# A change to a kernel

A Trainium2 kernel in raw Bass. Each change is traced through the code before it is run; then its result is given, and at the end why.

## The inputs

From the reference program:

~~~python
D_MODEL = 1024
BATCH = 1
SEQ = 256
DEPTH = 1
D_RNN = 1024
RNN_BLOCKS = 16
RNN_BLOCK = D_RNN // RNN_BLOCKS
CONV_W = 4
RGLRU_C = 8.0
N_HEADS = 8
HEAD_DIM = 64
V_DIM = 2 * HEAD_DIM
ATT_QK = N_HEADS * 2 * HEAD_DIM
ATT_V = N_HEADS * V_DIM
Q_BLOCK = 128
N_BRANCH = 2
D_IN = 2 * D_RNN + 2 * ATT_QK + ATT_V + N_BRANCH * D_MODEL
NUM_BUCKETS = 32
MAX_EXACT = NUM_BUCKETS // 2
MAX_DISTANCE = 128
N_EXPERTS = 32
TOP_K = 4
D_FF = D_MODEL
SWIGLU_LIMIT = 7.0
SWIGLU_ALPHA = 1.702
MOE_BLOCK = 128
EPS = 1e-6
NEG_INF = -1e30
kernel_name = 'hybrid_rglru_diffattn_moe_block'
_drawn_inputs = setup_inputs
def setup_inputs(seed: int = 0) -> dict:
    key = jax.random.key(seed)
    ks = jax.random.split(key, 32)
    L = DEPTH
    def nrm(k, shape, scale):
        return jax.random.normal(k, shape, jnp.float32) * scale
    a0 = jax.random.uniform(ks[9], (L, D_RNN), jnp.float32, 0.9, 0.999)
    return {
        'x': nrm(ks[0], (BATCH, SEQ, D_MODEL), 1.0),
        'norm_mix_g': 1.0 + nrm(ks[1], (L, D_MODEL), 0.05),
        'w_in': nrm(ks[2], (L, D_MODEL, D_IN), D_MODEL ** -0.5),
        'conv_w': nrm(ks[3], (L, CONV_W, D_RNN), CONV_W ** -0.5),
        'conv_b': nrm(ks[4], (L, D_RNN), 0.02),
        'w_rg_a': nrm(ks[5], (L, RNN_BLOCKS, RNN_BLOCK, RNN_BLOCK), RNN_BLOCK ** -0.5),
        'b_rg_a': nrm(ks[6], (L, RNN_BLOCKS, RNN_BLOCK), 0.02),
        'w_rg_x': nrm(ks[7], (L, RNN_BLOCKS, RNN_BLOCK, RNN_BLOCK), RNN_BLOCK ** -0.5),
        'b_rg_x': nrm(ks[8], (L, RNN_BLOCKS, RNN_BLOCK), 0.02),
        'lru_lambda': jnp.log(a0) - jnp.log1p(-a0),
        'diff_lambda_q1': nrm(ks[10], (L, HEAD_DIM), 0.1),
        'diff_lambda_k1': nrm(ks[11], (L, HEAD_DIM), 0.1),
        'diff_lambda_q2': nrm(ks[12], (L, HEAD_DIM), 0.1),
        'diff_lambda_k2': nrm(ks[13], (L, HEAD_DIM), 0.1),
        'subln_g': 1.0 + nrm(ks[14], (L, V_DIM), 0.05),
        'rel_bias_table': nrm(ks[15], (NUM_BUCKETS, N_HEADS), 0.3),
        'w_proj_rnn': nrm(ks[16], (L, D_RNN, D_MODEL), D_RNN ** -0.5),
        'w_proj_att': nrm(ks[17], (L, ATT_V, D_MODEL), ATT_V ** -0.5),
        'w_out': nrm(ks[18], (L, D_MODEL, D_MODEL), D_MODEL ** -0.5),
        'norm_ffn_g': 1.0 + nrm(ks[19], (L, D_MODEL), 0.05),
        'w_router': nrm(ks[20], (L, D_MODEL, N_EXPERTS), D_MODEL ** -0.5),
        'b_router': nrm(ks[21], (L, N_EXPERTS), 0.01),
        'w_gate_e': nrm(ks[22], (L, N_EXPERTS, D_MODEL, D_FF), D_MODEL ** -0.5),
        'b_gate_e': nrm(ks[23], (L, N_EXPERTS, D_FF), 0.02),
        'w_up_e': nrm(ks[24], (L, N_EXPERTS, D_MODEL, D_FF), D_MODEL ** -0.5),
        'b_up_e': nrm(ks[25], (L, N_EXPERTS, D_FF), 0.02),
        'w_down_e': nrm(ks[26], (L, N_EXPERTS, D_FF, D_MODEL), D_FF ** -0.5),
        'b_down_e': nrm(ks[27], (L, N_EXPERTS, D_MODEL), 0.02),
        'norm_final_g': 1.0 + nrm(ks[28], (D_MODEL,), 0.05),
    }
def setup_inputs(seed=0):
    import zlib
    import numpy as np
    out = dict(_drawn_inputs(seed))
    spreads = {}
    factors = {'b_rg_a': 20.541,
     'b_rg_x': 14.037,
     'diff_lambda_q1': 4.374,
     'b_gate_e': 6.717,
     'b_up_e': 8.0,
     'b_down_e': 6.354,
     'b_router': 2.73}
    for name, (base, spread) in spreads.items():
        noise = np.random.default_rng([zlib.crc32(name.encode()), seed]).standard_normal(out[name].shape)
        drawn = base * np.exp(spread * noise) if base else spread * noise
        out[name] = __import__('jax').numpy.asarray(drawn.astype(out[name].dtype))
    for name, factor in factors.items():
        out[name] = (out[name] * factor).astype(out[name].dtype)
    return out
~~~

## The kernel

This version passes the check below. Parts that the changes do not touch are left out, as marked.

~~~python
import math
from contextlib import ExitStack
import numpy as np
import concourse.bass as bass
from concourse import mybir
F32 = mybir.dt.float32
I32 = mybir.dt.int32
ALU = mybir.AluOpType
ACT = mybir.ActivationFunctionType
AX_X = mybir.AxisListType.X
P = 128
D = 1024
KC = D // P
T = 256
TT = T // P
H = 8
HD = 64
VD = 128
RB = 64
NBUCKET = 32
NE = 32
TOPK = 4
JB = 64
JOBS = 50
MORE = JOBS - NE
CH = 512
NQ = 4
DIFFS = 384
EPS = 1e-6
NEG = -1e30
LIMIT = 7.0
SWIGLU_ALPHA = 1.702
RGLRU_C = 8.0
LAM_INIT = 0.8 - 0.6 * math.exp(-0.3 * 0)
GELU_A = 0.044715
GELU_B = math.sqrt(2.0 / math.pi)
V_CONVW, V_CONVB, V_BA, V_BX, V_LAM, V_SUB = 0, 32, 40, 48, 56, 64
NV = 65
MIX = ["xr", "v", "q", "k", "gr", "g0", "g1"]
COLUMN = {"xr": 0, "gr": D, "q": 2 * D, "k": 3 * D, "v": 4 * D, "g0": 5 * D, "g1": 6 * D}
STREAM = [(m, c) for m in MIX + ["prnn", "patt", "out"] for c in range(D // CH)]
UNITS = ([(m, c, b) for m, c in STREAM if m != "out" for b in range(2)]
         + [("out", c, t) for t in range(TT) for c in range(D // CH)])
def unit(name, n=0):
    return [i for i, (m, _, _) in enumerate(UNITS) if m == name][n]
def units_through(i):
    return max(u for u, (m, c, _) in enumerate(UNITS) if (m, c) == STREAM[i]) + 1
def bucket_onehot():
    out = np.zeros((NBUCKET + 1, DIFFS), np.float32)
    half = NBUCKET // 2
    for m in range(DIFFS):
        n = T - 1 - m
        if n < 0:
            b = NBUCKET
        elif n < half:
            b = n
        else:
            b = min(half + int(math.log(n / half) / math.log(128 / half) * half), NBUCKET - 1)
        out[b, m] = 1.0
    return out
SIGNALS = """gain_loaded gain_turned gain_ready x_loaded_0 x_loaded_1 vectors_loaded
block_diagonals_cleared block_diagonals_loaded onehot_loaded
rel_loaded lambda_vectors_loaded bias_vector_stored bias_tile_loaded router_loaded ffn_norm_loaded
final_norm_loaded
bias_rows_loaded x_again_loaded out_stored
identity_ready constants_ready query_zeros_ready bias_rows_cleared gates_turned_cleared
down_biases_cleared job_tiles_cleared
x_squared x_ms x_std x_normed vectors_turned vectors_ready norm_turned norm_low_ready norm_high_ready
bias_vector_done bias_vector_ready lambda_sums_ready lambda_exps_ready softplus_in
softplus_exp softplus_ready conv_ready gates_done gates_out decay_ready multiplier_in
multiplier_ready scan_ready gelu_square gelu_in gelu_tanh rnn_ready
scores_done scores_ready exps_done weights_ready weights_turned weights_out head_done head_out
heads_squared heads_summed heads_ms heads_std att_ready merged mixed
unit_done unit_out projection_out
mixed_squared mixed_gained mixed_ms mixed_std mixed_inverse ffn_low ffn_high ffn_turned ffn_low_out ffn_high_out
logits_turned logits_biased logits_done top_ready route_exps mask_ready mask_turned weight_ready
weight_turned weight_out slots_ready slot_columns_done slot_columns_ready overflow_ready ends_done
jobs_ready late_columns_done job_table_ready
result_ready result_squared result_gained result_ms result_std result_inverse fin_low fin_high""".split()
JOB_SIGNALS = """selection gathered gather_out gather_turned input expert_onehot gate_done gate_clamped
sigmoid gate_ready up_done up_clamped activation weighted_selection scatter_turned scatter_ready
activation_turned activation_out down_done output_half_out output_out scattered_first scattered""".split()
def hybrid_block(nc, A, out):
    with ExitStack() as ctx:
        def sb(name, shape, dt=F32):
            return ctx.enter_context(nc.sbuf_tensor(name, shape, dt))
        def sem(name):
            return ctx.enter_context(nc.semaphore(name))
        WG = sb("w_gate_sb", [P, KC, D])
        WU = sb("w_up_sb", [P, KC, D])
        WD = sb("w_down_sb", [P, KC, D])
        wst = WD[:, :, :].rearrange("p a n -> p (a n)").rearrange("p (s k n) -> p s k n", s=2, k=KC)
        arena = sb("arena", [P, 12, 2048])
        def tile(n, a=KC, off=0, size=2048):
            return arena[:, n, off:off + size].rearrange("p (a b) -> p a b", a=a)
        hT = tile(0)
        hn = tile(1, TT)
        oT = tile(1)
        xrT = tile(2)
        xcT = tile(3)
        rT = tile(4)
        iT = tile(5)
        yrT = tile(6)
        onehot = arena[0:NBUCKET + 1, 6, 0:DIFFS]
        bias_vec = arena[0:H, 6, DIFFS:2 * DIFFS]
        blkd = tile(7, 16)
        qz = [tile(7), tile(8)]
        osq = tile(7)
        orr = tile(8)
        kT = tile(9)
        yaT = tile(9)
        vS = tile(10, TT)
        x2 = tile(10, TT)
        tb = tile(11)
        WG_ODD = arena[:, 0:4, :].rearrange("p a n -> p (a n)").rearrange("p (k n) -> p k n", k=KC)
        scat = arena[:, 4, 0:512].rearrange("p (h t n) -> p h t n", h=2, t=TT)
        sel = tile(4, TT, 512, TT * JB)
        selw = tile(4, TT, 640, TT * 2 * JB)
        ohb = arena[:, 4, 896:896 + JB]
        jcol = tile(4, TT, 1024, TT * JOBS)
        gcol = tile(4, TT, 1024 + TT * JOBS, TT * JOBS)
        ohj = arena[:, 4, 1280:1280 + JOBS]
        junk = arena[:, 4, 1408:1408 + CH]
        gfrow = arena[:, 5, 0:D]
        brow = arena[:, 6, :].rearrange("p (m n) -> p m n", m=2)
        h2 = tile(7, TT)
        hfT = tile(8)
        xg = arena[:, 8, 0:512]
        xgT = [tile(8, 4, 512, 512), tile(5, 4, D, 512)]
        gm, uc = arena[:, 8, 1024:1536], arena[:, 8, 1536:2048]
        g2row = arena[:, 9, 0:D]
        bdrow = arena[:, 9, D:2 * D]
        sg, av = arena[:, 11, 0:512], arena[:, 11, 512:1024]
        avT = tile(11, 4, 1024, 512)
        ys = [arena[:, 11, 1536:2048], arena[:, 5, 1536:2048]]
        def rt(off, *shape):
            ap = arena[:, 11, off:off + math.prod(shape)]
            return ap.rearrange("p (a b) -> p a b", a=shape[0]) if len(shape) == 2 else ap
# ... lines 139 to 148 left out
        under = arena[0:1, 11, 1840:1840 + MORE // 2]
        ident = sb("ident", [P, P])
        ones = sb("ones", [P, T])
        iota_slot = sb("iota_slot", [P, 2 * JB])
# ... lines 153 to 159 left out
        sp = sb("sp", [P, 8, KC])
        wr = sb("wr", [P, KC, NE])
        brt = sb("brt", [NE, 1])
        rel = sb("rel", [NBUCKET + 1, H])
        lamv = sb("lamv", [P, 4, HD])
        lam = sb("lam", [P, 8])
        small = sb("small", [P, TT, 8])
        sc = sb("sc", [P, 2, 768])
        wm = sb("wm", [P, 384])
        wT = sb("wT", [P, 384])
        st = sb("st", [P, 2, 12])
        jobi = sb("jobi", [1, 64], I32)
        bank = [ctx.enter_context(nc.psum_tensor(f"bank{i}", [P, 512], F32)) for i in range(8)]
        def halves(ps):
            return ps[:, :].rearrange("p (a b) -> p a b", a=2)
        def quarters(ps):
            return ps[:, :].rearrange("p (a b) -> p a b", a=4)
        head_size = P * (DIFFS + 1)
        scratch = nc.dram_tensor("bias_scratch", (H, head_size), F32, kind="Internal").ap()
        s = {n: sem(n) for n in SIGNALS}
        job = {n: sem(f"job_{n}") for n in JOB_SIGNALS}
        chunk_loaded = [sem("chunk_loaded_0"), sem("chunk_loaded_1")]
        loaded = {m: [sem(f"{m}_loaded_{q}") for q in range(NQ)] for m in ("gate", "gate_odd", "up", "down")}
        used = {m: sem(f"{m}_used") for m in ("gate", "up", "down")}
        dve_order = sem("dve_order")
        W_EXP = {"gate": (A["w_gate_e"], WG), "gate_odd": (A["w_gate_e"], WG_ODD), "up": (A["w_up_e"], WU), "down": (A["w_down_e"], WD)}
        def broadcast(a, shape):
            return bass.AP(a.tensor, a.offset, [[0, P], [1, shape]])
        block = ctx.enter_context(nc.Block())
        @block.sync
        def _(eng):
# ... lines 191 to 193 left out
            def chunk(i):
                m, c = STREAM[i]
                if m in COLUMN:
                    w, col = A["w_in"][0], COLUMN[m] + c * CH
                else:
                    w, col = A[{"prnn": "w_proj_rnn", "patt": "w_proj_att", "out": "w_out"}[m]][0], c * CH
                if i >= 2:
                    eng.wait_ge(s["unit_done"], units_through(i - 2))
                eng.dma_start(wst[:, i % 2], w[:, col:col + CH].rearrange("(k p) n -> p k n", p=P)
                              ).then_inc(chunk_loaded[i % 2], 16)
# ... lines 204 to 215 left out
            for n, name in enumerate(["diff_lambda_q1", "diff_lambda_k1", "diff_lambda_q2", "diff_lambda_k2"]):
                eng.dma_start(lamv[:, n, :], broadcast(A[name], HD)).then_inc(s["lambda_vectors_loaded"], 16)
            eng.wait_ge(s["block_diagonals_cleared"], 1)
            for g, name in enumerate(["w_rg_a", "w_rg_x"]):
# ... lines 220 to 232 left out
            back = bass.AP(scratch.tensor, scratch.offset + P - 1, [[DIFFS, P], [head_size, H], [1, T]])
            eng.dma_start(tb[:, :, :], back).then_inc(s["bias_tile_loaded"], 16)
            def expert_load(m, q, expert):
                w, place = W_EXP[m]
                rows = D // NQ
                src = w[0][expert, q * rows:(q + 1) * rows, :].rearrange("a (k p) n -> p (a k) n", p=P)
                eng.dma_start(place[:, q * KC // NQ:(q + 1) * KC // NQ, :], src).then_inc(loaded[m][q], 16)
            first_late = STREAM.index(("gr", 0))
            for i in range(3, len(STREAM)):
# ... lines 242 to 250 left out
                if i == STREAM.index(("prnn", 1)):
                    eng.wait_ge(s["head_done"], H)
                    for t in range(TT):
                        eng.dma_start(x2[:, t, :], A["x"][0, t * P:(t + 1) * P, :]).then_inc(s["x_again_loaded"], 16)
            eng.wait_ge(s["bias_rows_cleared"], 1)
            eng.dma_start(brow[0:NE, 0, :], A["b_gate_e"][0]).then_inc(s["bias_rows_loaded"], 16)
            eng.dma_start(brow[0:NE, 1, :], A["b_up_e"][0]).then_inc(s["bias_rows_loaded"], 16)
# ... lines 258 to 266 left out
            def expert_of(n):
                e = eng.value_load(jobi[0:1, n:n + 1] if isinstance(n, int) else jobi[0:1, bass.ds(n, 1)], min_val=0, max_val=NE - 1)
                return bass.ds(e, 1)
            def matrix(place, m, expert, n, extra=0):
                for q in range(NQ):
                    if m == "down" and q == NQ - 1:
                        eng.wait_ge(job["down_done"], n + (extra + 1))
                    else:
                        signals = NQ - 1 if m == "down" else NQ
                        eng.wait_ge(used[m], n * signals + (extra * signals + q + 1))
                    expert_load(place, q, expert)
# ... lines 278 to 294 left out
            for t in range(TT):
                for half, ready in enumerate((s["fin_low"], s["fin_high"])):
                    eng.wait_ge(ready, t + 1)
                    eng.dma_start(out[0, t * P:(t + 1) * P, half * CH:(half + 1) * CH],
                                  h2[:, t, half * CH:(half + 1) * CH]).then_inc(s["out_stored"], 16)
            eng.wait_ge(s["out_stored"], 16 * 2 * TT)
        @block.gpsimd
        def _(eng):
            eng.memset(ident[:, :], 0.0).then_inc(s["identity_ready"], 1)
            eng.wait_ge(s["identity_ready"], 1)
            eng.affine_select(out=ident[:, :], in_=ident[:, :], compare_op=ALU.not_equal, fill=1.0, base=0,
                              pattern=[[-1, P]], channel_multiplier=1).then_inc(s["identity_ready"], 1)
            eng.wait_ge(s["identity_ready"], 2)
            eng.memset(rel[NBUCKET:NBUCKET + 1, :], NEG).then_inc(s["constants_ready"], 1)
            eng.wait_ge(s["constants_ready"], 1)
            eng.memset(blkd[:, :, :], 0.0).then_inc(s["block_diagonals_cleared"], 1)
            eng.wait_ge(s["block_diagonals_cleared"], 1)
            eng.memset(ones[:, :], 1.0).then_inc(s["constants_ready"], 1)
            eng.wait_ge(s["constants_ready"], 2)
            eng.iota(iota_slot[:, :].rearrange("p (a b) -> p a b", a=2), [[0, 2], [1, JB]], base=1,
                     channel_multiplier=0, allow_small_or_imprecise_dtypes=True).then_inc(s["constants_ready"], 1)
            eng.wait_ge(s["constants_ready"], 3)
            eng.iota(iota_job[:, :], [[1, JOBS]], base=0, channel_multiplier=0,
                     allow_small_or_imprecise_dtypes=True).then_inc(s["constants_ready"], 1)
            eng.wait_ge(s["constants_ready"], 4)
            eng.iota(ecol[:, :], [[1, 1]], base=0, channel_multiplier=1,
                     allow_small_or_imprecise_dtypes=True).then_inc(s["constants_ready"], 1)
            eng.wait_ge(s["constants_ready"], 5)
            eng.memset(tri[:, :], 1.0).then_inc(s["constants_ready"], 1)
            eng.wait_ge(s["constants_ready"], 6)
            eng.affine_select(out=tri[:, :], in_=tri[:, :], compare_op=ALU.is_ge, fill=0.0, base=0,
                              pattern=[[1, NE]], channel_multiplier=-1).then_inc(s["constants_ready"], 1)
            eng.wait_ge(s["constants_ready"], 7)
            eng.wait_ge(s["gates_done"], KC)
            eng.memset(qz[0][HD:P, :, :], 0.0).then_inc(s["query_zeros_ready"], 1)
            eng.wait_ge(s["query_zeros_ready"], 1)
            eng.memset(qz[1][0:HD, :, :], 0.0).then_inc(s["query_zeros_ready"], 1)
            eng.wait_ge(s["scores_ready"], H)
            eng.memset(gateT, 0.0).then_inc(s["gates_turned_cleared"], 1)
            eng.wait_ge(s["gates_turned_cleared"], 1)
            eng.wait_ge(s["unit_done"], unit("prnn", 3) + 1)
            eng.memset(brow[:, :, :], 0.0).then_inc(s["bias_rows_cleared"], 1)
            eng.wait_ge(s["bias_rows_cleared"], 1)
            eng.wait_ge(s["unit_done"], unit("patt", 3) + 1)
            eng.memset(bdrow, 0.0).then_inc(s["down_biases_cleared"], 1)
            eng.wait_ge(s["down_biases_cleared"], 1)
            eng.wait_ge(s["merged"], 4)
            eng.memset(ohj, 0.0).then_inc(s["job_tiles_cleared"], 1)
        @block.scalar
        def _(eng):
            for t in range(TT):
                eng.wait_ge(s[f"x_loaded_{t}"], 16)
                eng.activation(tile(2 + t)[:, 0:4, :].rearrange("p a b -> p (a b)"), hn[:, t, :], ACT.Square,
                               scale=D ** -0.5, accum_out=small[:, t, 0:1]).then_inc(s["x_squared"], 1)
                eng.wait_ge(s["x_ms"], t + 1)
                eng.activation(small[:, t, 3:4], small[:, t, 2:3], ACT.Sqrt).then_inc(s["x_std"], 1)
            eng.wait_ge(s["gain_ready"], 1)
            for t in range(TT):
                eng.wait_ge(s["norm_turned"], 2 * t + 1)
                for c in range(KC // 2):
                    eng.activation(hT[:, c, t * P:(t + 1) * P], bank[2 + 2 * t][:, c * P:(c + 1) * P],
                                   ACT.Copy, scale=gainT[:, c:c + 1]
                                   ).then_inc(s["norm_low_ready"], 1)
            eng.wait_ge(s["softplus_in"], 1)
            eng.activation(sp[:, 1, :], sp[:, 0, :], ACT.Exp, scale=-1.0).then_inc(s["softplus_exp"], 1)
            eng.wait_ge(s["lambda_sums_ready"], 2)
            eng.activation(lam[:, 2:4], lam[:, 0:2], ACT.Exp).then_inc(s["lambda_exps_ready"], 1)
            def unit_out(u):
                m, c, b = UNITS[u]
                ps = bank[u % 2]
                f = 4 * c + 2 * b
                eng.wait_ge(s["unit_done"], u + 1)
                if m == "v":
                    ins = eng.activation(vS[:, b, c * CH:(c + 1) * CH], ps[:, :], ACT.Copy)
                elif m == "q":
                    eng.wait_ge(s["query_zeros_ready"], 2)
                    eng.activation(qz[0][0:HD, f:f + 2, :], halves(ps)[0:HD], ACT.Copy, scale=HD ** -0.5)
                    ins = eng.activation(qz[1][HD:P, f:f + 2, :], halves(ps)[HD:P], ACT.Copy, scale=HD ** -0.5)
                elif m in ("g0", "g1"):
                    ins = eng.activation((iT if m == "g0" else rT)[:, f:f + 2, :], halves(ps), ACT.Tanh, scale=0.5)
                else:
                    if m == "gr":
                        eng.wait_ge(s["scan_ready"], 1)
                    ins = eng.activation({"xr": xrT, "k": kT, "gr": xrT}[m][:, f:f + 2, :], halves(ps), ACT.Copy)
                ins.then_inc(s["unit_out"], 1)
            for u in range(unit("xr"), unit("v", 3) + 1):
                unit_out(u)
            eng.wait_ge(s["vectors_ready"], 1)
            for n in range(KC):
                eng.wait_ge(s["gates_done"], n + 1)
                for b in range(2):
                    g, c = n // 4, 2 * (n % 4) + b
# ... lines 387 to 395 left out
            for c in range(KC):
                eng.activation(xrT[:, c, :], rT[:, c, :], ACT.Exp, scale=sp[:, 4, c:c + 1]
                               ).then_inc(s["decay_ready"], 1)
            unit_out(unit("k"))
            eng.wait_ge(s["bias_tile_loaded"], 16)
            for c in range(KC):
                eng.activation(yrT[:, c, :], rT[:, c, :], ACT.Tanh, scale=sp[:, 5, c:c + 1]
                               ).then_inc(s["decay_ready"], 1)
            for n in range(1, 4):
                unit_out(unit("k", n))
            eng.wait_ge(s["multiplier_in"], 1)
            eng.activation(rT[:, :, :], rT[:, :, :], ACT.Sqrt).then_inc(s["multiplier_ready"], 1)
            def exps(h):
                b = h % 2
                eng.wait_ge(s["scores_ready"], h + 1)
                for n, (o, w) in enumerate(((0, 256), (256, 256), (512, 128), (640, 128))):
                    eng.activation(sc[:, b, o:o + w], sc[:, b, o:o + w], ACT.Exp, bias=st[:, b, n:n + 1],
                                   accum_out=st[:, b, 4 + n:5 + n]).then_inc(s["exps_done"], 1)
            def weights_out(h):
                if h >= 1:
                    eng.wait_ge(s["head_done"], h)
                eng.wait_ge(s["weights_turned"], h + 1)
                eng.activation(wT[:, :], bank[5][:, 0:384], ACT.Copy).then_inc(s["weights_out"], 1)
            def head_out(h):
                eng.wait_ge(s["head_done"], h + 1)
                eng.activation(oT[:, h, :], bank[6][:, 0:T], ACT.Copy
                               ).then_inc(s["head_out"], 1)
            for step in range(12):
                unit_out(unit("gr") + step)
                if step < H:
                    exps(step)
                if 1 <= step <= H:
                    weights_out(step - 1)
                if 2 <= step <= H + 1:
                    head_out(step - 2)
                if step == 4:
                    eng.wait_ge(s["unit_out"], unit("gr", 3) + 1)
                    eng.activation(xcT[:, :, :], xrT[:, :, :], ACT.Square).then_inc(s["gelu_square"], 1)
                if step == 7:
                    eng.wait_ge(s["gelu_in"], 1)
                    eng.activation(xcT[:, :, :], xcT[:, :, :], ACT.Tanh, scale=GELU_B).then_inc(s["gelu_tanh"], 1)
            eng.wait_ge(s["head_out"], H)
            eng.activation(osq[:, :, :], oT[:, :, :], ACT.Square).then_inc(s["heads_squared"], 1)
            eng.wait_ge(s["heads_ms"], 4)
            eng.activation(orr[:, :, :], orr[:, :, :], ACT.Sqrt).then_inc(s["heads_std"], 1)
            def squares(ready, squared, first):
                for n in range(first, first + 2):
                    t, c = divmod(n, 2)
                    eng.wait_ge(ready, n + 1)
                    if n > 0:
                        eng.wait_ge(squared, n)
                    eng.activation(junk, x2[:, t, c * CH:(c + 1) * CH], ACT.Square, scale=D ** -0.5,
                                   accum_out=small[:, t, c:c + 1]).then_inc(squared, 1)
            def norm(t, name, done):
                eng.wait_ge(s[f"{name}_ms"], t + 1)
                eng.activation(small[:, t, 3:4], small[:, t, 2:3], ACT.Sqrt).then_inc(s[f"{name}_std"], 1)
                eng.wait_ge(s[f"{name}_gained"], t + 1)
                eng.wait_ge(s[f"{name}_inverse"], t + 1)
                eng.activation(h2[:, t, CH:D], h2[:, t, CH:D], ACT.Copy, scale=small[:, t, 4:5]).then_inc(done, 1)
            def exps_of_logits(t):
                eng.wait_ge(s["top_ready"], t + 1)
                eng.activation(r_exp[:, t, :], r_log[:, t, :], ACT.Exp, bias=r_nmx[:, t:t + 1]
                               ).then_inc(s["route_exps"], 1)
# ... lines 459 to 469 left out
            eng.activation(st[:, 0, 0:1], ones[:, 0:1], ACT.Sigmoid)
            eng.wait_ge(s["gates_turned_cleared"], 1)
            eng.wait_ge(s["weight_turned"], 1)
            eng.activation(gateT[0:NE, :], bank[1][0:NE, 0:T], ACT.Copy).then_inc(s["weight_out"], 1)
            eng.sem_inc(job["activation_out"], 1)
            eng.sem_inc(job["output_out"], 1)
            eng.wait_ge(job["gathered"], 1)
            eng.activation(xg, bank[2][:, :], ACT.Copy).then_inc(job["gather_out"], 1)
            eng.wait_ge(job["gather_turned"], 1)
            eng.activation(xgT[0], quarters(bank[2]), ACT.Copy).then_inc(job["input"], 1)
            eng.wait_ge(s["job_table_ready"], 1)
            jobs = eng.value_load(jobi[0:1, JOBS:JOBS + 1], min_val=NE, max_val=JOBS - 2)
            def one_job(j, parity):
                eng.wait_ge(job["activation"], j + 1)
                eng.wait_ge(job["gate_clamped"], j + 1)
                eng.activation(sg, gm, ACT.Sigmoid, scale=SWIGLU_ALPHA).then_inc(job["sigmoid"], 1)
                eng.wait_ge(job["gathered"], j + 2)
                eng.activation(xg, bank[2][:, :], ACT.Copy).then_inc(job["gather_out"], 1)
                eng.wait_ge(job["gather_turned"], j + 2)
                eng.activation(xgT[1 - parity], quarters(bank[2]), ACT.Copy).then_inc(job["input"], 1)
                if parity == 0:
                    eng.wait_ge(job["scattered"], j + 1)
                eng.wait_ge(job["scatter_turned"], j + 2)
                turned = bank[3][:, 0:TT * P].rearrange("p (t n) -> p t n", t=TT)
                eng.activation(scat[0:JB, parity], turned[0:JB], ACT.Copy)
                eng.activation(scat[JB:P, 1 - parity], turned[JB:P], ACT.Copy).then_inc(job["scatter_ready"], 1)
                eng.wait_ge(job["activation_turned"], j + 2)
                eng.activation(avT, quarters(bank[1]), ACT.Copy).then_inc(job["activation_out"], 1)
                eng.wait_ge(job["down_done"], j + 1)
                eng.activation(ys[1 - parity][JB:P], bank[3][JB:P, :], ACT.Copy).then_inc(job["output_half_out"], 1)
                eng.activation(ys[parity][0:JB], bank[3][0:JB, :], ACT.Copy).then_inc(job["output_out"], 1)
            with eng.Fori(0, jobs, 2) as j:
                one_job(j, 0)
# ... lines 503 to 508 left out
        def _(eng):
            count = [0]
            def link(ins):
                count[0] += 1
                ins.then_inc(dve_order, 1)
                eng.wait_ge(dve_order, count[0])
# ... lines 515 to 566 left out
                    def tap(w):
                        return pvT[:, V_CONVW + w * KC + c:V_CONVW + w * KC + c + 1]
# ... lines 569 to 578 left out
            eng.wait_ge(s["gates_out"], KC)
            eng.wait_ge(s["gates_done"], KC)
            link(eng.tensor_tensor(iT[:, :, :], iT[:, :, :], xcT[:, :, :], ALU.mult))
            eng.wait_ge(s["decay_ready"], 2 * KC)
            link(eng.tensor_scalar(xcT[:, :, :], yrT[:, :, :], 1.0, None, ALU.add))
            link(eng.reciprocal(xcT[:, :, :], xcT[:, :, :]))
            eng.scalar_tensor_tensor(out=rT[:, :, :], in0=yrT[:, :, :], scalar=2.0, in1=xcT[:, :, :],
                                     op0=ALU.mult, op1=ALU.mult).then_inc(s["multiplier_in"], 1)
            eng.wait_ge(s["multiplier_ready"], 1)
            link(eng.tensor_tensor(iT[:, :, :], iT[:, :, :], rT[:, :, :], ALU.mult))
            for c in range(KC):
                ins = eng.tensor_tensor_scan(yrT[:, c, :], xrT[:, c, :], iT[:, c, :], 0.0, ALU.mult, ALU.add)
            ins.then_inc(s["scan_ready"], 1)
            def scores_in(h):
                b = h % 2
                eng.wait_ge(s["scores_done"], h + 1)
                s1 = sc[:, b, 0:512].rearrange("p (n k) -> p n k", n=2)
                s0 = sc[:, b, 512:768].rearrange("p (n k) -> p n k", n=2)
                ps0 = bank[4][:, 0:T].rearrange("p (n k) -> p n k", n=2)
                if h == 0:
                    eng.wait_ge(s["bias_tile_loaded"], 16)
                link(eng.tensor_tensor(s1, halves(bank[2 + b]), tb[:, h:h + 1, :].to_broadcast([P, 2, T]), ALU.add))
                link(eng.tensor_tensor(s0, ps0, tb[:, h:h + 1, P:T].to_broadcast([P, 2, P]), ALU.add))
                eng.tensor_reduce(st[:, b, 8:10], s1, AX_X, ALU.max)
                link(eng.tensor_reduce(st[:, b, 10:12], s0, AX_X, ALU.max))
                eng.tensor_scalar(st[:, b, 0:4], st[:, b, 8:12], -1.0, None, ALU.mult
                                  ).then_inc(s["scores_ready"], 1)
            def weights_in(h):
                b = h % 2
                eng.wait_ge(s["exps_done"], 4 * (h + 1))
                link(eng.reciprocal(st[:, b, 8:12], st[:, b, 4:8]))
                link(eng.tensor_scalar(st[:, b, 4:8], st[:, b, 8:12], lam[:, 5:6], None, ALU.mult))
                eng.tensor_scalar(sc[:, b, 256:512], sc[:, b, 256:512], st[:, b, 5:6], None, ALU.mult)
                link(eng.tensor_scalar(sc[:, b, 640:768], sc[:, b, 640:768], st[:, b, 7:8], None, ALU.mult))
                if h >= 1:
                    eng.wait_ge(s["weights_turned"], h)
                eng.scalar_tensor_tensor(out=wm[:, 0:256], in0=sc[:, b, 0:256], scalar=st[:, b, 8:9],
                                         in1=sc[:, b, 256:512], op0=ALU.mult, op1=ALU.add)
                eng.scalar_tensor_tensor(out=wm[:, 256:384], in0=sc[:, b, 512:640], scalar=st[:, b, 10:11],
                                         in1=sc[:, b, 640:768], op0=ALU.mult, op1=ALU.add
                                         ).then_inc(s["weights_ready"], 1)
# ... lines 620 to 635 left out
            def gated(u):
                m, c, b = UNITS[u]
                f = 4 * c + 2 * b
                g = iT if m == "prnn" else rT
                eng.wait_ge(s["unit_done"], u + 1)
                ins = eng.scalar_tensor_tensor(out=g[:, f:f + 2, :], in0=g[:, f:f + 2, :], scalar=1.0,
                                               in1=halves(bank[u % 2]), op0=ALU.add, op1=ALU.mult)
                ins.then_inc(s["projection_out"], 1)
                if m == "patt":
                    eng.wait_ge(s["projection_out"], u + 1 - unit("prnn"))
                    eng.tensor_tensor(iT[:, f:f + 2, :], iT[:, f:f + 2, :], rT[:, f:f + 2, :], ALU.add
                                      ).then_inc(s["merged"], 1)
# ... lines 648 to 665 left out
            def norm(t, name, gain, done):
                eng.tensor_tensor(h2[:, t, :], x2[:, t, :], gain, ALU.mult).then_inc(s[f"{name}_gained"], 1)
                eng.wait_ge(s[f"{name}_squared"], 2 * t + 2)
                eng.tensor_scalar(small[:, t, 2:3], small[:, t, 0:1], small[:, t, 1:2], EPS, ALU.add, ALU.add
                                  ).then_inc(s[f"{name}_ms"], 1)
                eng.wait_ge(s[f"{name}_std"], t + 1)
                eng.reciprocal(small[:, t, 4:5], small[:, t, 3:4]).then_inc(s[f"{name}_inverse"], 1)
                eng.wait_ge(s[f"{name}_inverse"], t + 1)
                eng.wait_ge(s[f"{name}_gained"], t + 1)
                eng.tensor_scalar(h2[:, t, 0:CH], h2[:, t, 0:CH], small[:, t, 4:5], None, ALU.mult).then_inc(done, 1)
# ... lines 676 to 689 left out
            def top(t):
                eng.wait_ge(s["logits_done"], t + 1)
                link(eng.tensor_copy(r_log[:, t, :], bank[2 + t][:, 0:NE]))
                link(eng.max(r_max[:, t, :], r_log[:, t, :]))
                eng.tensor_scalar(r_nmx[:, t:t + 1], r_max[:, t, 0:1], -1.0, None, ALU.mult
                                  ).then_inc(s["top_ready"], 1)
# ... lines 696 to 713 left out
            def logits_in(t):
                eng.wait_ge(s["logits_turned"], t + 1)
                eng.tensor_scalar(r_logT[:, t * P:(t + 1) * P], bank[6 + t][0:NE, 0:P], brt[:, 0:1], None, ALU.add
                                  ).then_inc(s["logits_biased"], 1)
# ... lines 718 to 742 left out
            def select(n):
                for t in range(TT):
                    ins = eng.tensor_scalar(sel[:, t, :], iota_slot[:, 0:JB], jcol[:, t, n], None, ALU.is_equal)
                ins.then_inc(job["selection"], 1)
            def expert_onehot(n):
                eng.tensor_scalar(ohb, ones[:, 0:JB], ohj[:, n], None, ALU.mult).then_inc(job["expert_onehot"], 1)
# ... lines 749 to 807 left out
        def _(eng):
            eng.wait_ge(s["identity_ready"], 2)
            eng.wait_ge(s["gain_loaded"], 16)
            eng.transpose(bank[7][:, 0:KC], gain[:, :], ident[0:KC, 0:KC]).then_inc(s["gain_turned"], 1)
            def turn(src, t, ready, turned):
                for half in range(2):
                    eng.wait_ge(ready[half], t + 1)
                    for c in range(4):
                        f = 4 * half + c
                        ins = eng.transpose(bank[2 + 2 * t + half][:, c * P:(c + 1) * P], src[:, t, f * P:(f + 1) * P],
                                            ident[:, :])
                    ins.then_inc(turned, 1)
            for t in range(TT):
                turn(hn, t, [s["x_normed"]] * 2, s["norm_turned"])
            def product(u, rhs=None, lhsT=None, ready=None):
                m, c, b = UNITS[u]
                i = STREAM.index((m, c))
                if b == 0:
                    eng.wait_ge(chunk_loaded[i % 2], 16 * (i // 2 + 1))
                if u >= 2:
                    if u - 2 < unit("prnn"):
                        eng.wait_ge(s["unit_out"], u - 1)
                    elif u - 2 < unit("out"):
                        eng.wait_ge(s["projection_out"], u - 1 - unit("prnn"))
                    else:
                        eng.wait_ge(s["mixed"], u - 1 - unit("out"))
                w = wst[:, i % 2]
                ps = bank[u % 2]
                if rhs is not None:
                    for n in range(2):
                        for k in range(KC):
                            if ready is not None and n == 0:
                                eng.wait_ge(*ready(k))
                            ins = eng.matmul(ps[:, n * T:(n + 1) * T], w[:, k, (2 * b + n) * P:(2 * b + n + 1) * P],
                                             rhs[:, k, :], start=(k == 0), stop=(k == KC - 1))
                else:
                    for k in range(KC):
                        if ready is not None:
                            eng.wait_ge(*ready(k))
                        ins = eng.matmul(ps[:, :], lhsT[:, k, b * P:(b + 1) * P], w[:, k, :],
                                         start=(k == 0), stop=(k == KC - 1))
                ins.then_inc(s["unit_done"], 1)
            for n in range(4):
                product(unit("xr") + n, rhs=hT, ready=None if n else lambda k: (
                    (s["norm_low_ready"], KC // 2 + k + 1) if k < KC // 2 else (s["norm_high_ready"], k + 1)))
                if n == 0:
                    eng.wait_ge(s["gain_ready"], 1)
                    eng.wait_ge(s["vectors_loaded"], 16 * 6)
                    eng.transpose(bank[7][:, 0:NV], pv[:, :], ident[0:NV, 0:NV]).then_inc(s["vectors_turned"], 1)
                    eng.wait_ge(s["constants_ready"], 1)
                    eng.wait_ge(s["rel_loaded"], 16)
                    eng.wait_ge(s["onehot_loaded"], 16)
                    eng.matmul(bank[6][0:H, 0:DIFFS], rel[:, :], onehot, start=True, stop=True
                               ).then_inc(s["bias_vector_done"], 1)
            for n in range(4):
                product(unit("v") + n, lhsT=hT)
            eng.wait_ge(s["block_diagonals_loaded"], 64)
            for n in range(KC):
# ... lines 866 to 868 left out
                for b in range(2):
                    g, c = n // 4, 2 * (n % 4) + b
                    ins = eng.matmul(bank[2 + n % 6][:, b * T:(b + 1) * T], blkd[:, g * KC + c, :], xcT[:, c, :],
                                     start=True, stop=True)
                ins.then_inc(s["gates_done"], 1)
            for n in range(4):
                product(unit("q") + n, rhs=hT)
            for n in range(4):
                product(unit("k") + n, rhs=hT)
            eng.wait_ge(s["gates_out"], KC)
            def scores(h):
                if h == 0:
                    eng.wait_ge(s["unit_out"], unit("k", 3) + 1)
                if h >= 1:
                    eng.wait_ge(s["scores_ready"], h)
                for n in range(2):
                    eng.matmul(bank[2 + h % 2][:, n * T:(n + 1) * T], qz[n][:, h, P:T], kT[:, h, :],
                               start=True, stop=True)
                for n in range(2):
                    ins = eng.matmul(bank[4][:, n * P:(n + 1) * P], qz[n][:, h, 0:P], kT[:, h, 0:P], start=True, stop=True)
                ins.then_inc(s["scores_done"], 1)
            def turn_weights(h):
                eng.wait_ge(s["weights_ready"], h + 1)
                if h >= 1:
                    eng.wait_ge(s["weights_out"], h)
                eng.transpose(bank[5][:, 0:P], wm[:, 256:384], ident[:, :])
                eng.transpose(bank[5][:, P:2 * P], wm[:, 0:P], ident[:, :])
                eng.transpose(bank[5][:, 2 * P:3 * P], wm[:, P:2 * P], ident[:, :]).then_inc(s["weights_turned"], 1)
            def head(h):
                eng.wait_ge(s["weights_out"], h + 1)
                if h >= 1:
                    eng.wait_ge(s["head_out"], h)
                v = [vS[:, t, h * VD:(h + 1) * VD] for t in range(TT)]
                eng.matmul(bank[6][:, 0:P], v[0], wT[:, 0:P], start=True, stop=True)
                eng.matmul(bank[6][:, P:T], v[0], wT[:, P:T], start=True, stop=False)
                eng.matmul(bank[6][:, P:T], v[1], wT[:, T:T + P], start=False, stop=True
                           ).then_inc(s["head_done"], 1)
            for step in range(12):
                product(unit("gr") + step, rhs=hT)
                if step < H:
                    scores(step)
                if 1 <= step <= H:
                    turn_weights(step - 1)
                if 2 <= step <= H + 1:
                    head(step - 2)
            eng.wait_ge(s["rnn_ready"], 1)
            product(unit("prnn"), rhs=yrT)
            eng.wait_ge(s["heads_squared"], 1)
            for n in range(4):
                eng.matmul(bank[2 + n][:, :], ones[:, 0:P], osq[:, 2 * n:2 * n + 2, :].rearrange("p a b -> p (a b)"),
                           start=True, stop=True).then_inc(s["heads_summed"], 1)
            for n in range(1, 4):
                product(unit("prnn", n), rhs=yrT)
            for n in range(4):
                product(unit("patt", n), rhs=yaT, ready=None if n else lambda k: (s["att_ready"], k // 2 + 1))
            def logits(t):
                eng.wait_ge(s["ffn_low_out"], t + 1)
                eng.wait_ge(s["ffn_high_out"], t + 1)
                for k in range(KC):
                    ins = eng.matmul(bank[6 + t][0:NE, 0:P], wr[:, k, :], hfT[:, k, t * P:(t + 1) * P],
                                     start=(k == 0), stop=(k == KC - 1))
                ins.then_inc(s["logits_turned"], 1)
            def turn_logits(t):
                eng.wait_ge(s["logits_biased"], t + 1)
                eng.transpose(bank[2 + t][:, 0:NE], r_logT[:, t * P:(t + 1) * P], ident[0:NE, 0:NE]
                              ).then_inc(s["logits_done"], 1)
            for n in range(3):
# ... lines 936 to 944 left out
            def keep_warm(n):
                for _ in range(n):
                    eng.matmul(bank[7][:, 0:T], ones[:, 0:P], ones[:, :], start=True, stop=True)
            keep_warm(2)
            eng.wait_ge(s["mixed"], 4)
            for ready, src, ps, turned in (("mask_ready", r_mask, bank[0], "mask_turned"),
                                           ("weight_ready", r_gate, bank[1], "weight_turned")):
                for t in range(TT):
                    eng.wait_ge(s[ready], t + 1)
                    ins = eng.transpose(ps[0:NE, t * P:(t + 1) * P], src[:, t, :], ident[:, :])
                ins.then_inc(s[turned], 1)
            keep_warm(1)
# ... lines 957 to 961 left out
            def open_sum(n):
                t, h = divmod(n, 2)
                eng.matmul(bank[4 + n][:, :], gateT[:, t * P:(t + 1) * P], bdrow[:, h * CH:(h + 1) * CH],
                           start=True, stop=True, skip_group_check=True)
            eng.wait_ge(s["overflow_ready"], 1)
            eng.wait_ge(s["constants_ready"], 7)
            eng.matmul(bank[3][0:NE, 0:1], tri[:, :], novf, start=True, stop=True)
            eng.matmul(bank[3][0:1, 1:2], ones[0:NE, 0:1], novf, start=True, stop=True).then_inc(s["ends_done"], 1)
            def pair(ps, lhsT, w, swap=0, **flags):
                for h in range(2):
                    b = h ^ swap
                    ins = eng.matmul(ps[b * JB:(b + 1) * JB, :], lhsT, w[:, h * CH:(h + 1) * CH], **flags)
                return ins
            def block_of(turned, k):
                return turned[:, k % 4, (k // 4) * JB:(k // 4 + 1) * JB]
            def gather():
                for t in range(TT):
                    ins = pair(bank[2], sel[:, t, :], h2[:, t, :], start=(t == 0), stop=(t == TT - 1))
                ins.then_inc(job["gathered"], 1)
            def turn_gather():
                for c in range(4):
                    ins = eng.transpose(bank[2][:, c * P:(c + 1) * P], xg[:, c * P:(c + 1) * P], ident[:, :])
                ins.then_inc(job["gather_turned"], 1)
# ... lines 985 to 1004 left out
            turn_gather()
            def contraction(m, parity, ps, row, w, arrived, count, ready, between=None, n=None):
                for q in range(NQ):
                    if q == NQ - 1 and between is not None:
                        between()
                    eng.wait_ge(arrived[q], count)
                    for k in (2 * q, 2 * q + 1):
                        ins = pair(ps, block_of(xgT[parity], k), w[:, k, :], start=(k == 0), stop=False)
                    ins.then_inc(used[m], 1)
                if n is not None:
                    eng.wait_ge(job["expert_onehot"], n)
                pair(ps, ohb, brow[:, row, :], start=False, stop=True).then_inc(job[ready], 1)
            def gate(n, parity, count, between=None):
                eng.wait_ge(job["input"], n)
                place = ("gate", "gate_odd")[parity]
                contraction("gate", parity, bank[0], 0, (WG, WG_ODD)[parity], loaded[place], count, "gate_done", between,
                            n)
            def one_job(j, parity, next_count=None):
                def turn_next():
                    eng.wait_ge(job["gather_out"], j + 2)
                    turn_gather()
                def turn_activation():
                    eng.wait_ge(job["activation"], j + 2)
                    for c in range(4):
                        ins = eng.transpose(bank[1][:, c * P:(c + 1) * P], av[:, c * P:(c + 1) * P], ident[:, :])
                    ins.then_inc(job["activation_turned"], 1)
# ... lines 1031 to 1077 left out
_INS = ["x", "norm_mix_g", "w_in", "conv_w", "conv_b", "w_rg_a", "b_rg_a", "w_rg_x", "b_rg_x", "lru_lambda",
# ... lines 1079 to 1081 left out
def kernel(**inputs):
# ... lines 1083 to 1086 left out
    for name in _INS:
        a = np.ascontiguousarray(inputs[name])
        arrays[f"in_{name}"] = a
        args[name] = nc.dram_tensor(f"in_{name}", a.shape, mybir.dt.from_np(a.dtype), kind="ExternalInput").ap()
    arrays["in_bucket_onehot"] = bucket_onehot()
    args["bucket_onehot"] = nc.dram_tensor("in_bucket_onehot", (NBUCKET + 1, DIFFS), F32, kind="ExternalInput").ap()
    result = nc.dram_tensor("out_0", (1, T, D), F32, kind="ExternalOutput").ap()
# ... lines 1094 to 1097 left out
~~~

## The check

Each version is built for the chip and then run in the instruction-level simulator with its race detector on. The run must end, and the outputs must be finite and agree with the reference within bounds. A version can fail by a data race, a semaphore race, a deadlock, NaN or inf, wrong values, a read of memory that it has not written, or a refusal by the build. The simulator fills memory that was never written with NaN and refuses most reads of bytes that still belong to an earlier tile.

## Change 1, to the kernel above

~~~diff
--- before.py
+++ after.py
@@ -63,7 +63,7 @@
 rel_loaded lambda_vectors_loaded bias_vector_stored bias_tile_loaded router_loaded ffn_norm_loaded
 final_norm_loaded
 bias_rows_loaded x_again_loaded out_stored
-identity_ready constants_ready query_zeros_ready bias_rows_cleared gates_turned_cleared
+identity_ready constants_ready bias_rows_cleared gates_turned_cleared
 down_biases_cleared job_tiles_cleared
 x_squared x_ms x_std x_normed vectors_turned vectors_ready norm_turned norm_low_ready norm_high_ready
 bias_vector_done bias_vector_ready lambda_sums_ready lambda_exps_ready softplus_in
@@ -104,7 +104,7 @@
         onehot = arena[0:NBUCKET + 1, 6, 0:DIFFS]
         bias_vec = arena[0:H, 6, DIFFS:2 * DIFFS]
         blkd = tile(7, 16)
-        qz = [tile(7), tile(8)]
+        qT = tile(7)
         osq = tile(7)
         orr = tile(8)
         kT = tile(9)
@@ -169,7 +169,10 @@
         wT = sb("wT", [P, 384])
         st = sb("st", [P, 2, 12])
         jobi = sb("jobi", [1, 64], I32)
-        bank = [ctx.enter_context(nc.psum_tensor(f"bank{i}", [P, 512], F32)) for i in range(8)]
+        edge = [ctx.enter_context(nc.psum_tensor(f"bank{i}", [P, 512], F32)) for i in (0, 1)]
+        both = [ctx.enter_context(nc.psum_tensor(f"banks{i}", [P, 2, 512], F32)) for i in (2, 4)]
+        last = [ctx.enter_context(nc.psum_tensor(f"bank{i}", [P, 512], F32)) for i in (6, 7)]
+        bank = edge + [two[:, n, :] for two in both for n in range(2)] + last
         def halves(ps):
             return ps[:, :].rearrange("p (a b) -> p a b", a=2)
         def quarters(ps):
@@ -325,10 +328,6 @@
             eng.affine_select(out=tri[:, :], in_=tri[:, :], compare_op=ALU.is_ge, fill=0.0, base=0,
                               pattern=[[1, NE]], channel_multiplier=-1).then_inc(s["constants_ready"], 1)
             eng.wait_ge(s["constants_ready"], 7)
-            eng.wait_ge(s["gates_done"], KC)
-            eng.memset(qz[0][HD:P, :, :], 0.0).then_inc(s["query_zeros_ready"], 1)
-            eng.wait_ge(s["query_zeros_ready"], 1)
-            eng.memset(qz[1][0:HD, :, :], 0.0).then_inc(s["query_zeros_ready"], 1)
             eng.wait_ge(s["scores_ready"], H)
             eng.memset(gateT, 0.0).then_inc(s["gates_turned_cleared"], 1)
             eng.wait_ge(s["gates_turned_cleared"], 1)
@@ -367,9 +366,8 @@
                 if m == "v":
                     ins = eng.activation(vS[:, b, c * CH:(c + 1) * CH], ps[:, :], ACT.Copy)
                 elif m == "q":
-                    eng.wait_ge(s["query_zeros_ready"], 2)
-                    eng.activation(qz[0][0:HD, f:f + 2, :], halves(ps)[0:HD], ACT.Copy, scale=HD ** -0.5)
-                    ins = eng.activation(qz[1][HD:P, f:f + 2, :], halves(ps)[HD:P], ACT.Copy, scale=HD ** -0.5)
+                    eng.wait_ge(s["gates_done"], KC)
+                    ins = eng.activation(qT[:, f:f + 2, :], halves(ps), ACT.Copy, scale=HD ** -0.5)
                 elif m in ("g0", "g1"):
                     ins = eng.activation((iT if m == "g0" else rT)[:, f:f + 2, :], halves(ps), ACT.Tanh, scale=0.5)
                 else:
@@ -415,10 +413,10 @@
                 if h >= 1:
                     eng.wait_ge(s["head_done"], h)
                 eng.wait_ge(s["weights_turned"], h + 1)
-                eng.activation(wT[:, :], bank[5][:, 0:384], ACT.Copy).then_inc(s["weights_out"], 1)
+                eng.activation(wT[:, :], bank[6][:, 0:384], ACT.Copy).then_inc(s["weights_out"], 1)
             def head_out(h):
                 eng.wait_ge(s["head_done"], h + 1)
-                eng.activation(oT[:, h, :], bank[6][:, 0:T], ACT.Copy
+                eng.activation(oT[:, h, :], bank[7][:, 0:T], ACT.Copy
                                ).then_inc(s["head_out"], 1)
             for step in range(12):
                 unit_out(unit("gr") + step)
@@ -594,11 +592,10 @@
                 eng.wait_ge(s["scores_done"], h + 1)
                 s1 = sc[:, b, 0:512].rearrange("p (n k) -> p n k", n=2)
                 s0 = sc[:, b, 512:768].rearrange("p (n k) -> p n k", n=2)
-                ps0 = bank[4][:, 0:T].rearrange("p (n k) -> p n k", n=2)
                 if h == 0:
                     eng.wait_ge(s["bias_tile_loaded"], 16)
-                link(eng.tensor_tensor(s1, halves(bank[2 + b]), tb[:, h:h + 1, :].to_broadcast([P, 2, T]), ALU.add))
-                link(eng.tensor_tensor(s0, ps0, tb[:, h:h + 1, P:T].to_broadcast([P, 2, P]), ALU.add))
+                link(eng.tensor_tensor(s1, both[b][:, :, 0:T], tb[:, h:h + 1, :].to_broadcast([P, 2, T]), ALU.add))
+                link(eng.tensor_tensor(s0, both[b][:, :, T:T + P], tb[:, h:h + 1, P:T].to_broadcast([P, 2, P]), ALU.add))
                 eng.tensor_reduce(st[:, b, 8:10], s1, AX_X, ALU.max)
                 link(eng.tensor_reduce(st[:, b, 10:12], s0, AX_X, ALU.max))
                 eng.tensor_scalar(st[:, b, 0:4], st[:, b, 8:12], -1.0, None, ALU.mult
@@ -879,29 +876,30 @@
             def scores(h):
                 if h == 0:
                     eng.wait_ge(s["unit_out"], unit("k", 3) + 1)
-                if h >= 1:
-                    eng.wait_ge(s["scores_ready"], h)
+                if h >= 2:
+                    eng.wait_ge(s["scores_ready"], h - 1)
+                half = [slice(0, HD), slice(HD, P)]
                 for n in range(2):
-                    eng.matmul(bank[2 + h % 2][:, n * T:(n + 1) * T], qz[n][:, h, P:T], kT[:, h, :],
-                               start=True, stop=True)
+                    eng.matmul(both[h % 2][:, n, 0:T], qT[half[n], h, P:T], kT[half[n], h, :], start=True, stop=True)
                 for n in range(2):
-                    ins = eng.matmul(bank[4][:, n * P:(n + 1) * P], qz[n][:, h, 0:P], kT[:, h, 0:P], start=True, stop=True)
+                    ins = eng.matmul(both[h % 2][:, n, T:T + P], qT[half[n], h, 0:P], kT[half[n], h, 0:P],
+                                     start=True, stop=True)
                 ins.then_inc(s["scores_done"], 1)
             def turn_weights(h):
                 eng.wait_ge(s["weights_ready"], h + 1)
                 if h >= 1:
                     eng.wait_ge(s["weights_out"], h)
-                eng.transpose(bank[5][:, 0:P], wm[:, 256:384], ident[:, :])
-                eng.transpose(bank[5][:, P:2 * P], wm[:, 0:P], ident[:, :])
-                eng.transpose(bank[5][:, 2 * P:3 * P], wm[:, P:2 * P], ident[:, :]).then_inc(s["weights_turned"], 1)
+                eng.transpose(bank[6][:, 0:P], wm[:, 256:384], ident[:, :])
+                eng.transpose(bank[6][:, P:2 * P], wm[:, 0:P], ident[:, :])
+                eng.transpose(bank[6][:, 2 * P:3 * P], wm[:, P:2 * P], ident[:, :]).then_inc(s["weights_turned"], 1)
             def head(h):
                 eng.wait_ge(s["weights_out"], h + 1)
                 if h >= 1:
                     eng.wait_ge(s["head_out"], h)
                 v = [vS[:, t, h * VD:(h + 1) * VD] for t in range(TT)]
-                eng.matmul(bank[6][:, 0:P], v[0], wT[:, 0:P], start=True, stop=True)
-                eng.matmul(bank[6][:, P:T], v[0], wT[:, P:T], start=True, stop=False)
-                eng.matmul(bank[6][:, P:T], v[1], wT[:, T:T + P], start=False, stop=True
+                eng.matmul(bank[7][:, 0:P], v[0], wT[:, 0:P], start=True, stop=True)
+                eng.matmul(bank[7][:, P:T], v[0], wT[:, P:T], start=True, stop=False)
+                eng.matmul(bank[7][:, P:T], v[1], wT[:, T:T + P], start=False, stop=True
                            ).then_inc(s["head_done"], 1)
             for step in range(12):
                 product(unit("gr") + step, rhs=hT)
~~~

### Trace

1. Hunks in the diff's order.
   - `SIGNALS`: `query_zeros_ready` goes.
   - `qz = [tile(7), tile(8)]` becomes `qT = tile(7)`, so arena slab 8 loses its query half.
   - PSUM: eight [P, 512] tensors become two singles, two [P, 2, 512] tensors `both`, and two singles. `bank` is rebuilt from them, and entries 2 to 5 are slices.
   - gpsimd: the wait on `gates_done` and two memsets go.
   - scalar `unit_out`, case "q": one full-partition copy into `qT` after `gates_done >= KC`.
   - scalar `weights_out` and `head_out`: bank 5 becomes 6, and 6 becomes 7.
   - vector `scores_in`: both adds read `both[b]`, columns 0:256 and 256:384 of two banks.
   - tensor `scores`: K = 64 operands at partitions 0 or 64, output in `both[h % 2][:, n]`, and wait `scores_ready >= h - 1` from h = 2. `turn_weights` moves to bank 6 and `head` to bank 7.

2. PSUM layout. Each `both` tensor takes 2 × 512 × 4 = 4096 bytes per partition, two banks. The sum is 2 × 2048 + 2 × 4096 + 2 × 2048 = 16384 bytes, all of PSUM and equal to the old total. In creation order the tensors fall on banks 0, 1, 2-3, 4-5, 6, 7, so none straddles a bank unevenly. `two[:, n, :]` gives a [P, 512] view. Later uses such as `bank[2 + 2 * t][:, c * P:(c + 1) * P]` and `ps[:, :].rearrange(...)` slice a view, which `hT[:, c, ...]` and `halves(ps)[0:HD]` also do. The list order is edge, (both[0],0), (both[0],1), (both[1],0), (both[1],1), last, which gives indices 0 to 7 in order.

3. Query copy. Is slab 7 still read as `blkd` when `qT` is written? The gate matmuls read `blkd[:, g * KC + c, :]`, and each n ends in `ins.then_inc(s["gates_done"], 1)`, reaching 8 at n = 7. ACT now has `eng.wait_ge(s["gates_done"], KC)`, so all reads are finished. Could this wait block gates 6 and 7, which reuse banks 2 and 3? The call site of the q units is left out. The old `query_zeros_ready >= 2` itself followed `gates_done >= KC` on gpsimd, so the new wait cannot be met later than the old one. No new cycle appears.

4. Query contents. Unit q with c = 0, b = 0 has f = 0, and `halves(ps)` is [P, 2, 256], matching `qT[:, 0:2, :]`. The last, c = 1, b = 1, has f = 6. All 8 heads and all 128 partitions are written. Partitions 0:64 hold the first query of head h and 64:128 the second, where the old pair stored them beside zeros. Contracting 64 rows gives the same sum as contracting 128 with 64 zero products. The scale is still `HD ** -0.5`. One `unit_out` increment per unit remains, and `scores(0)` waits `unit("k", 3) + 1`, beyond every q unit.

5. Slab 8. Who relied on the memset there? Only `qz[1]`. The next user printed is `orr`, followed later by `hfT` and `xg`; no printed reader needs the zeros.

6. Legality of the K = 64 matmuls. Stationary `qT[64:128, h, P:T]` is [64, 128], moving `kT[64:128, h, :]` is [64, 256]; both start at partition 64. The Trainium skill on TensorE allows row starts 0, 32, 64 and 96, with the tile row following the operands. The output starts at partition 0 and covers 128. It occupies bytes 0 to 1023 of one bank; the small one uses bytes 1024 to 1535 of the same bank. No output crosses a bank.

7. Different row tiles can run concurrently. Do two of them write one bank? The order is: rows 0-63 to bank A, rows 64-127 to bank B, rows 0-63 to A, rows 64-127 to B. For h = 0, A = 2 and B = 3; for h = 1, A = 4 and B = 5; for h = 7 again 4 and 5. Each bank receives only one row tile, so the row-tile collision the Trainium skill's PSUM page warns of does not arise inside a head. Neighbours before and after (`product`, `turn_weights`) use all rows and banks 0, 1 or 6. The only increment, on the last matmul, covers the earlier three because the TensorE page states that concurrent MATMULs complete in program order.

8. Start flags. `start=True` on columns 256:384 clears written bits of the bank, not data. Columns 0:256 hold a finished single matmul that is not accumulated on again. In `head`, the only two-matmul sum is P:T in bank 7, issued consecutively with no start between.

9. Reuse of the score banks.
   - h = 0: `gates_out >= KC` precedes, so banks 2 to 7 have been drained of gates.
   - h = 1: banks 4 and 5, same cover, no further wait needed.
   - h = 2: wait `scores_ready >= 1`, the end of `scores_in(0)`, which read banks 2 and 3.
   - h = 7: wait `>= 6`, the end of `scores_in(5)`, on banks 4 and 5.
   `scores_ready` comes after both PSUM adds, each passed through `link`, which waits for completion. While DVE reads one pair, PE writes the other, so there is no bank conflict either.

10. The PE may now run one head further ahead. Does DVE overwrite `sc[:, b]` or `st[:, b]` too soon? `scores_in(h)` needs `scores_done >= h + 1`. PE issues `scores(h)` in step h after `turn_weights(h - 2)` in step h - 1, which waited `weights_ready >= h - 1`. Hence `weights_in(h - 2)` is complete, and it had waited `exps_done >= 4 * (h - 1)`. For h = 2 this means head 0's exps and combination are done; for h = 7, head 5's. The looser wait takes away nothing needed there.

11. DVE reads. `both[b][:, :, 0:T]` is [P, 2, 256] with step 512 between banks, and the target s1 is [P, 2, 256]. `both[b][:, :, T:T + P]` is [P, 2, 128], matching s0. The first dimension alone carries partitions. Only one tensor input is in PSUM. The Trainium skill's errata page states that one instruction may read several PSUM banks. Every column read was written by `scores(h)`.

12. Bank 6. `turn_weights(0)` writes it first; the bias-vector product and gates used it earlier, and `gates_out >= KC` covers the gate reads. Then for h >= 1 `weights_out >= h` orders ACT's read of 0:384 before the rewrite. The printed writer and reader both name bank 6.

13. Bank 7. `head` writes 0:256, ACT reads it, and `head_out >= h` guards the rewrite. Does `keep_warm`, also in bank 7, now collide with `head_out(7)`? ACT waits `head_out >= H`, squares, and increments `heads_squared`; PE waits that before the sums, long before `keep_warm(2)`. The order holds. The later logits in 6 and 7 follow the same wait.

14. `heads_summed` writes banks 2 to 5. Scores of heads 6 and 7 were last read there. `heads_squared` follows head 7, which follows `weights_ready` 8, which follows `scores_in(7)`. This closes banks 4 and 5 as well, which formerly held other contents. `osq` over slab 7 is written after that chain too, so `qT` is no longer read.

15. The removed gpsimd wait: the next wait is `scores_ready >= H`, which comes after every gate, so it implies `gates_done >= KC`. The clearing of `gateT` loses no order.

16. Weighing. No fault was found. The riskiest new access is the pair of row-tiled matmuls with an earlier bank reuse; it is closed by `both[h % 2][:, n, 0:T]`, which gives each row tile its own bank, and by `eng.wait_ge(s["scores_ready"], h - 1)`. The remaining doubt is whether the left-out lines use `bank` in a way that needs a tensor rather than a view. The forecast is a pass.

Verdict before the run: it passes the check (chance of passing: 91 in 100).

### Result

The version failed with a data race.

~~~text
RaceCondition: Single-core race (core 0)
READ(ones) without proper synchronization with prior op WRITE(ones) which is Pool instruction #10, but this READ is only synchronized with Pool instructions through #9.
Prior Instruction I-649 :  PL Memset wait:S[block_diagonals_cleared]>=1 out=[dt.float32@ones_set:[[256, 128], [1, 256]]] mode=Const constant=1065353216  update:S[constants_ready]++1
Current Instruction I-2296 :  PE Matmult wait:S[heads_squared]>=1 out=[dt.float32@banks2_set:[[1024, 128], [1, 512]]] in=[dt.float32@arena_set+14336:[[24576, 128], [1, 512]], dt.float32@ones_set:[[256, 128], [1, 128]]] start_tensor_calc=True stop_tensor_calc=True tile_size=(128, 128) tile_position=(0, 0)  update:S[heads_summed]++1
~~~

## Trying a fix

The message sets the PE read of `ones` in the first `heads_summed` matmul (I-2296) against Pool's memset of `ones` (I-649, Pool instruction #10); PE is synchronized with Pool only through #9. PE's `constants_ready >= 1` precedes that memset. Formerly Pool finished all seven constants before clearing the query zeros; ACT's q copy waited `query_zeros_ready >= 2`, and PE's `unit_out` waits inherited this. Replacing that wait with `gates_done >= KC` removed the chain, since `gates_done` comes from PE. PE needs its own wait before the sums. A count of 2 covers `ones`; 7 also covers `iota_slot`, `iota_job`, `ecol` and `tri`. ACT's later read of `ones[:, 0:1]` follows `heads_ms`, likely after DVE's wait on these sums, so the same wait serves it. The existing wait for 7 comes too late.

~~~diff
--- before.py
+++ after.py
@@ -912,4 +912,5 @@
             eng.wait_ge(s["rnn_ready"], 1)
             product(unit("prnn"), rhs=yrT)
+            eng.wait_ge(s["constants_ready"], 7)
             eng.wait_ge(s["heads_squared"], 1)
             for n in range(4):
~~~

Count 7 follows the completion of every constant write, including `ones`, and Pool reaches it without waiting for later PE work, so no deadlock is added. The sums and their consumers regain the order that the query zeros carried. The remaining risk is a left-out DVE or ACT line that reads a constant before these sums, or a later fault hidden until now. Those readers seem to belong to routing, so a pass is likely. Chance of passing: 88 in 100.

The patched version passed the check.

The run confirms that a PE wait before the sums ends the reported race; the patched version was not run on a chip. It cures the fault and keeps the whole change. Count 2 would cover `ones`; 7 asks more there, and PE's printed read of `tri` already had its own wait for 7. The pass also shows that the detector found ACT's read of `ones[:, 0:1]` ordered; that the DVE step behind `heads_ms` orders it remains a guess, since those lines are left out.

## Why change 1 failed

The rule, which the race detector applies, is that a read on one engine needs a chain of waits from the completion of the write on another. Before the change, `eng.wait_ge(s["query_zeros_ready"], 2)` on ACT protected PE's read, since PE's later waits on `unit_out` passed that order on.

The skill pages call engines independent and unsynchronized access a hazard, so the edge is missing on a chip too. Timing that happens to be harmless there would not be an order; neither version was run on a chip.

The trace in hindsight. Step 15 asked too little. It found that `gateT` keeps its order behind `scores_ready >= H`, but treated the removed Pool block as if it ordered only later Pool work. Step 5 likewise asked only who needed the zeros. Neither asked which completed Pool writes the deleted signal vouched for on ACT and PE.

The printed code shows it: `ones` is written second in the constants chain, and the only printed PE wait on `constants_ready` ahead of the sums is for 1. Step 14 visited these matmuls but checked their banks and `osq`, not their stationary operand `ones[:, 0:P]`. Step 3 compared the old and the new wait only for `blkd` and for a deadlock, not for what else the old one ordered. Step 16 therefore named the wrong risk, and its forecast of a pass was false. The 16384 bytes of step 2 and the `scores_ready` counts of step 9 hold, and the patched version leaves them as they were.

To carry over. When a change deletes a semaphore and its wait, list every read and write that the signalling engine had completed before it, constants such as `ones` included, and those of other engines that it had waited for by then. For each later conflicting access on the waiting engines, or on engines that they signal directly or through others, find another chain of waits that covers it.
